# A change to a kernel

A Trainium2 kernel in raw Bass. Each change is traced through the code before it is run; then its result is given, and at the end why.

## The inputs

From the reference program:

~~~python
D_MODEL = 1024
BATCH = 1
SEQ = 256
DEPTH = 1
DEC_BATCH = 1
DEC_SEQ = 64
PAST_LEN = 128
CHUNK = 64
LEFT_CHUNKS = 8
ATT_WINDOW = LEFT_CHUNKS * CHUNK
BAND = ATT_WINDOW + CHUNK
N_HEADS = 16
HEAD_DIM = 64
D_ATT = N_HEADS * HEAD_DIM
MAX_REL = 128
N_REL = 2 * MAX_REL + 1
D_CONV = D_MODEL
CONV_WIDTH = 31
N_EXPERTS = 32
TOP_K = 4
D_EXPERT = D_MODEL
SWIGLU_LIMIT = 7.0
SWIGLU_ALPHA = 1.702
MOE_BLOCK = 128
LN_EPS = 1e-5
NEG_INF = -1e30
DN_ALPHA = (2 * DEPTH) ** 0.25
DN_BETA = (8 * DEPTH) ** -0.25
C_IN = 3 * D_ATT + 2 * D_CONV + 2 * D_MODEL
SPLITS = (D_ATT, 2 * D_ATT, 3 * D_ATT, 3 * D_ATT + D_CONV, 3 * D_ATT + 2 * D_CONV,
          3 * D_ATT + 2 * D_CONV + D_MODEL)
kernel_name = 'streaming_band_attn_conformer_conv_moe'
~~~

The reference program's inputs, by name, type and shape:

~~~text
x_prompt: float32 [1, 256, 1024]
x_sample: float32 [1, 64, 1024]
cache_k: float32 [1, 1, 128, 16, 64]
cache_v: float32 [1, 1, 128, 16, 64]
state_conv: float32 [1, 1, 30, 1024]
w_in: float32 [1, 1024, 7168]
b_in: float32 [1, 7168]
rel_bias: float32 [1, 16, 257]
w_att_o: float32 [1, 1024, 1024]
w_dw: float32 [1, 31, 1024]
b_dw: float32 [1, 1024]
conv_ln_g: float32 [1, 1024]
conv_ln_b: float32 [1, 1024]
w_pw: float32 [1, 1024, 1024]
w_out: float32 [1, 1024, 1024]
b_out: float32 [1, 1024]
ln1_g: float32 [1, 1024]
ln1_b: float32 [1, 1024]
w_router: float32 [1, 1024, 32]
b_router: float32 [1, 32]
w_gate: float32 [1, 32, 1024, 1024]
b_gate: float32 [1, 32, 1024]
w_up: float32 [1, 32, 1024, 1024]
b_up: float32 [1, 32, 1024]
w_down: float32 [1, 32, 1024, 1024]
b_down: float32 [1, 32, 1024]
ln2_g: float32 [1, 1024]
ln2_b: float32 [1, 1024]
~~~

## The kernel

This version passes the check below. Parts that the changes do not touch are left out, as marked.

~~~python
from contextlib import ExitStack
import concourse.bass as bass
from concourse import mybir
ALU = mybir.AluOpType
ACT = mybir.ActivationFunctionType
AXX = mybir.AxisListType.X
F32 = mybir.dt.float32
BF16 = mybir.dt.bfloat16
F16 = mybir.dt.float16
I32 = mybir.dt.int32
U32 = mybir.dt.uint32
P = 128
D = 1024
KC = D // P
NP_, NS_ = 256, 64
T = NP_ + NS_
TT = [(0, 128), (128, 128), (256, 64)]
H, HD = 16, 64
PAIRS = H // 2
PAST = 128
KW = 31
HALO = KW - 1
UEXT = 384
US = HALO + NP_ + HALO
CONVN = NP_ + HALO + NS_
E = 32
TOPK = 4
SLOTS = 32
Q = P // SLOTS
MAXB = T // SLOTS
MAXREL = 128
NREL = 2 * MAXREL + 1
REV = 384
ALPHA = 2.0 ** 0.25
EPS = 1e-5
LIMIT = 7.0
SW_ALPHA = 1.702
SCALE = HD ** -0.5
NEG = -1e30
def encoder_step(nc, x_prompt, x_sample, cache_k, cache_v, state_conv, w_in, b_in, rel_bias, w_att_o,
# ... lines 41 to 43 left out
    rev_dram = nc.dram_tensor("rev_bias", [H, REV], F32, kind="Internal").ap()
    def rows(ap):
        return ap[0].rearrange("(c p) n -> p c n", p=P)
    w_in_v = rows(w_in).rearrange("p c (b s n) -> p c b s n", s=2, n=512)
# ... lines 48 to 56 left out
    with ctx:
        WB = KC * D
        S0 = 6 * WB
        SB = ctx.enter_context(nc.sbuf_tensor("SB", [P, S0 + 7995], F32))
        PS = ctx.enter_context(nc.psum_tensor("PS", [P, 8, 512], F32))
        def view(off, *dims, rows=P):
            n = 1
            for d in dims:
                n *= d
            ap = SB[0:rows, off:off + n]
            if len(dims) == 2:
                ap = ap.rearrange("p (a b) -> p a b", a=dims[0])
            if len(dims) == 3:
                ap = ap.rearrange("p (a b c) -> p a b c", a=dims[0], b=dims[1])
            return ap
        def view16(off, dt, *dims, rows=P):
            n = 1
            for d in dims:
                n *= d
            ap = SB[0:rows, off:off + (n + 1) // 2].bitcast(dt)
            if len(dims) == 2:
                ap = ap.rearrange("p (a b) -> p a b", a=dims[0])
            if len(dims) == 3:
                ap = ap.rearrange("p (a b c) -> p a b c", a=dims[0], b=dims[1])
            return ap
        wbuf = [view(i * WB, KC, D) for i in range(6)]
        WG, WU, WD = (wbuf[2], wbuf[0]), (wbuf[1], wbuf[5]), (wbuf[4], wbuf[3])
# ... lines 84 to 104 left out
        x1T = view(3 * WB + 3072, KC, T)
        ln1g_half, ln1b_half = (view(3 * WB + 6144 + i * 512, 512) for i in range(2))
# ... lines 107 to 124 left out
        xs = view(S0, 2560)
        yacc = view(S0 + 2560, 2560)
# ... lines 127 to 130 left out
        ysb = view(M0 + 768, 256)
        scat = view(M0 + 1024, T)
        bias = [view16(M0 + o, BF16, Q, 256, rows=96) for o in (1344, 2362)]
        ident = view(M0 + 1856, P)
# ... lines 135 to 143 left out
        sel = view(M0 + 2208, 3, SLOTS)
# ... lines 145 to 157 left out
        rstd = view(sm + 42, 3)
# ... lines 159 to 191 left out
        def sem(name):
            if name not in sems:
                sems[name] = ctx.enter_context(nc.semaphore(name))
            return sems[name]
        def apart(eng):
            eng.wait_ge(sem("tables_done"), 1)
        def load_halves(eng, buf, src, name, used=None, count=None):
            step = src.shape[1] // 2
            for h in range(2):
                if used is not None:
                    eng.wait_ge(sem(used[h]), count)
                eng.dma_start(buf[:, 4 * h:4 * h + 4, :], src[:, step * h:step * h + step, :]).then_inc(sem(f"{name}_{h}"), 16)
        def weights(v, e):
            return v[bass.ds(e, 1)].rearrange("a p c n -> p (a c) n")
        def by_chunk(row):
            return row.rearrange("p (b c) -> p c b", c=KC)
        def x_part(tt, half):
            if tt < 2:
                return xs[:, D * tt + 512 * half:D * tt + 512 * half + 512]
            return xs[64 * half:64 * half + 64, 2 * D:2 * D + 512]
        block = ctx.enter_context(nc.Block())
        @block.sync
        def _(sp):
            for tt in range(2):
                sp.dma_start(xtok[:, tt, :], x_prompt[0, P * tt:P * tt + P, :]).then_inc(sem(f"x{tt}_in"), 16)
            sp.dma_start(xtok[0:NS_, 2, :], x_sample[0]).then_inc(sem("x2_in"), 16)
            for k in range(4):
                c = slice(2 * k, 2 * k + 2)
                sp.dma_start(ring[0][:, c, :], w_in_v[:, c, 3, 0, :]).then_inc(sem(f"piece{k}" if k < 3 else "ring0"), 16)
            sp.dma_start(ring[1], w_in_v[:, :, 3, 1, :]).then_inc(sem("ring1"), 16)
            sp.dma_start(ck_tok, ck_v).then_inc(sem("ck_in"), 16)
            sp.dma_start(cv_tok, cv_v).then_inc(sem("cv_in"), 16)
            sp.dma_start(bv_bc, b_in[:, 2 * D:3 * D].broadcast_to([P, D])).then_inc(sem("bv_in"), 16)
            sp.dma_start(bout_bc, b_out.broadcast_to([P, D])).then_inc(sem("bout_in"), 16)
            for part in range(3):
                for which, b in enumerate((b_gate, b_up)):
                    sp.dma_start(raw[32 * part:32 * part + 32, which, :], b[0]).then_inc(sem("bias_in"), 16)
            for k in range(Q):
                sp.dma_start(ysb[32 * k:32 * k + 32, :], b_down[0, :, 256 * k:256 * k + 256]).then_inc(sem("bdown_in"), 16)
            def group(s, src, user, count):
                sp.wait_ge(sem(user), count)
                sp.dma_start(ring[s], src).then_inc(sem(f"ring{s}"), 16)
            with sp.Fori(1, 4) as i:
                for s in range(2):
# ... lines 236 to 246 left out
            def bias_rows(k):
                return bass.AP(tensor=rev_dram.tensor, offset=k * (H // 2) * REV, ap=[[1, P], [REV, H // 2], [1, 2 * P]])
# ... lines 249 to 262 left out
            sp.wait_ge(sem("bias_ready"), 1)
            sp.dma_start(ln1g_bc, ln1_g.broadcast_to([P, D])).then_inc(sem("ln1_in"), 16)
            sp.dma_start(ln1b_bc, ln1_b.broadcast_to([P, D])).then_inc(sem("ln1_in"), 16)
            for half in range(2):
                r, c = slice(64 * half, 64 * half + 64), slice(512 * half, 512 * half + 512)
                sp.dma_start(ln1g_half[r], ln1_g[:, c].broadcast_to([64, 512])).then_inc(sem("ln1_in"), 16)
                sp.dma_start(ln1b_half[r], ln1_b[:, c].broadcast_to([64, 512])).then_inc(sem("ln1_in"), 16)
            sp.dma_start(wr, rows(w_router)).then_inc(sem("wr_in"), 16)
            sp.dma_start(br_bc, b_router.broadcast_to([P, E])).then_inc(sem("wr_in"), 16)
            for s in range(2):
                group(s, w_out_v[:, :, s, :], "ao_mm", 4 * (s + 1))
# ... lines 274 to 280 left out
            sp.wait_ge(sem("out_mm"), 3)
            load_halves(sp, WG[1], wg_v[1], "wg1")
            sp.wait_ge(sem("k_out"), 32)
            load_halves(sp, WU[1], wu_v[1], "wu1")
            sp.wait_ge(sem("v_out"), 32)
            sp.wait_ge(sem("logit_mm"), 2)
            load_halves(sp, WD[1], wd_v[1], "wd1")
            sp.wait_ge(sem("tables_done"), 1)
            with sp.Fori(1, E // 2) as q:
                for par in range(2):
                    used = sp.value_load(tbl[0:1, bass.ds(q * 2 + (par - 1), 1)], min_val=1, max_val=200)
                    e = sp.value_load(order[0:1, bass.ds(q * 2 + par, 1)], min_val=0, max_val=E - 1)
                    load_halves(sp, WG[par], weights(wg_v, e), f"wg{par}", ["gate_half", "gate_done"], used)
                    load_halves(sp, WU[par], weights(wu_v, e), f"wu{par}", ["up_half", "up_done"], used)
                    load_halves(sp, WD[par], weights(wd_v, e), f"wd{par}", ["down_half", "down_done"], used)
            used = sp.value_load(tbl[0:1, E - 1:E], min_val=1, max_val=200)
            sp.wait_ge(sem("gate_done"), used)
            sp.dma_start(WG[0][:, 0, :], ln2_g.broadcast_to([P, D])).then_inc(sem("ln2_in"), 16)
            sp.dma_start(WG[0][:, 1, :], ln2_b.broadcast_to([P, D])).then_inc(sem("ln2_in"), 16)
            for half in range(2):
                r, c = slice(64 * half, 64 * half + 64), slice(512 * half, 512 * half + 512)
                sp.dma_start(WG[0][r, 5, 0:512], ln2_g[:, c].broadcast_to([64, 512])).then_inc(sem("ln2_in"), 16)
                sp.dma_start(WG[0][r, 6, 0:512], ln2_b[:, c].broadcast_to([64, 512])).then_inc(sem("ln2_in"), 16)
            for tt in range(2):
                sp.wait_ge(sem(f"y{tt}_ready"), 1)
                sp.dma_start(y_prompt[0, P * tt:P * tt + P, :], WG[0][:, 2 + tt, :]).then_inc(sem("y_out"), 16)
            sp.wait_ge(sem("y2_ready"), 1)
            for half in range(2):
                sp.dma_start(y_sample[0, :, 512 * half:512 * half + 512], WG[0][64 * half:64 * half + 64, 4, 0:512]).then_inc(sem("y_out"), 16)
            sp.wait_ge(sem("y_out"), 64)
            sp.wait_ge(sem("kv_out"), 32)
            sp.wait_ge(sem("conv_out"), 32)
        @block.gpsimd
        def _(pool):
            n = [0]
            def link(ins):
                n[0] += 1
                ins.then_inc(sem("pool_chain"), 1)
                pool.wait_ge(sem("pool_chain"), n[0])
            pool.sem_inc(sem("proj_evac"), 4)
            pool.sem_inc(sem("yadd"), 3)
            for name in ("gsig", "h_ready", "y_sb", "hT_ready", "bc_mm", "gath_mm", "sel_ready"):
                pool.sem_inc(sem(name), 1)
            link(pool.memset(ident, 0.0))
            pool.affine_select(ident, ident, pattern=[[-1, P]], compare_op=ALU.not_equal, fill=1.0,
                               base=0, channel_multiplier=1).then_inc(sem("ident_ready"), 1)
            pool.memset(mean_w, 1.0 / D).then_inc(sem("consts"), 1)
            pool.memset(eps_c, EPS).then_inc(sem("consts"), 1)
            pool.memset(uext[:, :, 0:HALO], 0.0).then_inc(sem("uext_zero"), 1)
            pool.iota(iota, [[1, E]], base=0, channel_multiplier=0,
                      allow_small_or_imprecise_dtypes=True).then_inc(sem("iota_ready"), 1)
            pool.iota(slotbase, [[SLOTS, MAXB]], base=0, channel_multiplier=0,
                      allow_small_or_imprecise_dtypes=True).then_inc(sem("iota_ready"), 1)
            pool.wait_ge(sem("ident_ready"), 1)
            pool.wait_ge(sem("iota_ready"), 2)
            for g in range(Q):
                s = slice(32 * g, 32 * g + 32)
                pool.tensor_copy(onehot[s, :], ident[s, s]).then_inc(sem("onehot_ready"), 1)
                pool.wait_ge(sem("onehot_ready"), g + 1)
            pool.wait_ge(sem("xT_mm"), KC)
            pool.wait_ge(sem("bout_in"), 16)
            for tt, (_, r) in enumerate(TT):
                link(pool.tensor_scalar(xtok[0:r, tt, :], xtok[0:r, tt, :], ALPHA, None, ALU.mult))
                pool.tensor_tensor(xtok[0:r, tt, :], xtok[0:r, tt, :], bout_bc[0:r], ALU.add).then_inc(sem("xr_ready"), 1)
# ... lines 345 to 362 left out
            link(pool.tensor_tensor(sel0, rank[:, :, 0:1].broadcast_to([P, 3, SLOTS]),
                                    iota.rearrange("p (a s) -> p a s", a=1).broadcast_to([P, 3, SLOTS]), ALU.subtract))
            pool.tensor_scalar(sel0, sel0, 0.0, None, ALU.is_equal).then_inc(sem("sel0_ready"), 1)
            pool.wait_ge(sem("tables_done"), 1)
            with pool.Fori(0, E) as k:
# ... lines 368 to 370 left out
                with pool.Fori(0, blocks) as b:
# ... lines 372 to 383 left out
                    pool.wait_ge(sem("sel_off"), i + 1)
                    pool.tensor_scalar(sel, sel, 0.0, None, ALU.is_equal).then_inc(sem("sel_ready"), 1)
                    pool.wait_ge(sem("bc_mm"), i + 1)
                    pool.wait_ge(sem("sel_ready"), i + 2)
# ... lines 388 to 393 left out
            pool.wait_ge(sem("sel_ready"), total + 1)
            pool.tensor_tensor(sel, sel, sel, ALU.subtract).then_inc(sem("sel_ready"), 1)
            pool.wait_ge(sem("ln2_in"), 96)
            pool.wait_ge(sem("unit2"), 1)
            pool.tensor_tensor(WG[0][:, 2, :], WG[0][:, 2, :], WG[0][:, 1, :], ALU.add).then_inc(sem("y0_ready"), 1)
        @block.scalar
        def _(act):
# ... lines 401 to 411 left out
            act.wait_ge(sem("par_ready"), 1)
            def tile(i, s, t, dst, func, col):
                act.wait_ge(sem("proj_mm"), i * 8 + (s * 4 + t + 1))
                c = s * 4 + t
                act.activation(dst[:, bass.ds(c, 1), :].rearrange("p a n -> p (a n)"), PS[:, t, 0:T], func,
                               bias=parT[:, bass.ds(col + c, 1)]).then_inc(sem("proj_evac"), 1)
            for i, (dst, func, col) in enumerate([(ua, ACT.Identity, 24), (ub, ACT.Sigmoid, 32),
# ... lines 419 to 422 left out
                if i == 0:
                    for c in range(KC):
                        act.wait_ge(sem("proj_mm"), c + 1)
                        act.activation(dst[:, c, :], PS[:, c, 0:T], func, bias=parT[:, col + c:col + c + 1]).then_inc(sem("proj_evac"), 1)
                    continue
                with act.Fori(0, 2) as s:
# ... lines 429 to 455 left out
            def exps(j):
                pr = probs[j % 2]
                act.wait_ge(sem("scores_ready"), j + 1)
                k = 6 * (j % 2)
                for a, (o, w) in enumerate([(0, 256), (256, 256), (512, 128), (640, 128), (768, 192)]):
                    ins = act.activation(pr[:, o:o + w], pr[:, o:o + w], ACT.Exp, bias=nmax[:, k + a:k + a + 1],
                                         accum_out=psumr[:, k + a:k + a + 1])
                ins.then_inc(sem("exp_done"), 1)
            def evac_p(j):
                pt = pT[j % 2]
                act.wait_ge(sem("p_mm"), j + 1)
                if j == 0:
                    act.wait_ge(sem("conv_out"), 32)
                act.copy(pt[:, 0:512], PS[:, 3, :])
                act.copy(pt[:, 512:896], PS[:, 4, 0:384])
                act.copy(pt[0:64, 896:1024], PS[0:64, 4, 384:512]).then_inc(sem("pT_ready"), 1)
            def evac_o(j):
                act.wait_ge(sem("o_mm"), j + 1)
                act.copy(oT[:, j, :], PS[:, 5, 0:T]).then_inc(sem("o_ready"), 1)
# ... lines 475 to 481 left out
            for b in range(6):
                tt, half = b // 2, b % 2
                r = TT[tt][1]
                act.wait_ge(sem("ktok_mm"), b + 1)
                act.copy(ktok[0:r, tt, half * 512:half * 512 + 512], PS[0:r, 4 + b % 4, :]).then_inc(sem("ktok_ready"), 1)
            def std1(tt):
                r = P
                act.wait_ge(sem("var1"), tt + 1)
                act.activation(rstd[0:r, tt:tt + 1], mv[0:r, tt, 1:2], ACT.Sqrt, bias=eps_c[0:r]).then_inc(sem("std1"), 1)
            def turned_x1(tt):
                act.wait_ge(sem("x1T_mm"), tt + 1)
                act.copy(x1T[:, :, P * tt:P * tt + P], PS[:, 2 * tt:2 * tt + 2, :].rearrange("p b (c n) -> p (b c) n", c=4))\
                   .then_inc(sem("x1T_a"), 1)
# ... lines 495 to 510 left out
            with act.Fori(0, total) as i:
# ... lines 512 to 514 left out
                act.wait_ge(sem("down_done"), i + 1)
                act.copy(ysb, PS[:, 2, 256:512]).then_inc(sem("y_sb"), 1)
            for tt in range(3):
                act.wait_ge(sem("var2"), tt + 1)
                act.activation(rstd[:, tt:tt + 1], mv[:, tt, 1:2], ACT.Sqrt, bias=eps_c).then_inc(sem("std2"), 1)
                if tt == 0:
                    act.wait_ge(sem("scaled2"), 1)
                    act.wait_ge(sem("rstd2"), 1)
                    act.activation(WG[0][:, 2, :], WG[0][:, 2, :], ACT.Copy, scale=rstd[:, 0:1]).then_inc(sem("unit2"), 1)
        @block.vector
        def _(dve):
            n = [0]
            def link(ins):
                n[0] += 1
                ins.then_inc(sem("dve_chain"), 1)
                dve.wait_ge(sem("dve_chain"), n[0])
# ... lines 531 to 546 left out
            for c in range(KC):
                dve.wait_ge(sem("proj_evac"), 4 + 8 + c + 1)
                dve.tensor_tensor(uext[:, c, HALO:HALO + NP_], ua[:, c, 0:NP_], ub[:, c, 0:NP_], ALU.mult).then_inc(sem("u_ready"), 1)
                dve.tensor_tensor(uext[:, c, US:US + NS_], ua[:, c, NP_:T], ub[:, c, NP_:T], ALU.mult).then_inc(sem("u_ready"), 1)
            dve.wait_ge(sem("iota_ready"), 2)
            dve.wait_ge(sem("onehot_ready"), Q)
# ... lines 553 to 569 left out
            dve.wait_ge(sem("mean_mm"), 1)
            def over_chunks(ap, n):
                return ap.rearrange("p (a n) -> p a n", a=1).broadcast_to([P, KC, n])
            dve.tensor_tensor(zc[:, :, 0:NP_], yc[:, :, 0:NP_], over_chunks(PS[:, 4, 0:NP_], NP_),
# ... lines 574 to 577 left out
            def values(s, tt):
                dve.wait_ge(sem("v_mm"), [(0, 0), (0, 1), (0, 2), (1, 0), (1, 1)].index((s, tt)) + 1)
                for s in range(2) if tt == 2 else [s]:
                    c = slice(512 * s, 512 * s + 512)
                    r = slice(0, P) if tt < 2 else slice(64 * s, 64 * s + 64)
                    dve.tensor_tensor(vtok[0:TT[tt][1], tt, c], PS[r, 2 * s + tt if tt < 2 else 6, :], bv_bc[r, c], ALU.add)\
                       .then_inc(sem("v_ready"), 1)
# ... lines 585 to 593 left out
            values(1, 1)
            def bias_cols(ap, b0, w):
                top = 2 * P - 1 - b0
                return ap[:, :, top:top - w:-1] if top >= w else ap[:, :, top::-1]
# ... lines 598 to 619 left out
            def normalise(j):
                pr = probs[j % 2]
                k = 6 * (j % 2)
                dve.wait_ge(sem("exp_done"), j + 1)
                link(dve.reciprocal(rsum[:, k:k + 5], psumr[:, k:k + 5]))
                for a, (o, n, w) in enumerate([(0, 2, 256), (512, 2, 128), (768, 1, 192)]):
                    v = pr[:, o:o + n * w].rearrange("p (h k) -> p h k", h=n)
                    ins = dve.tensor_tensor(v, v, rsum[:, k + 2 * a:k + 2 * a + n].rearrange("p (h a) -> p h a", a=1)
                                            .broadcast_to([P, n, w]), ALU.mult)
                ins.then_inc(sem("probs_ready"), 1)
# ... lines 630 to 645 left out
            def unit(tt, n):
                dve.wait_ge(sem("std1"), tt + 1)
                link(dve.reciprocal(rstd[:, tt:tt + 1], rstd[:, tt:tt + 1]))
            def norm1(tt):
                v = xtok[:, tt, :]
                w = v.rearrange("p (s n) -> p s n", s=2)
                dve.wait_ge(sem("out_mm"), tt + 1)
                dve.tensor_tensor(w, w, PS[:, 2 * tt:2 * tt + 2, :], ALU.add).then_inc(sem("x1_pre"), 1)
                dve.wait_ge(sem("x1_pre"), tt + 1)
                for s in range(2):
                    ins = dve.bn_stats(stats[:, tt, 6 * s:6 * s + 6], v[:, 512 * s:512 * s + 512])
                link(ins)
                dve.bn_aggr(mv[:, tt, :], stats[:, tt, :]).then_inc(sem("var1"), 1)
                dve.wait_ge(sem("var1"), tt + 1)
                dve.wait_ge(sem("ln1_in"), 96)
                dve.scalar_tensor_tensor(v, v, mv[:, tt, 0:1], ln1g_bc, ALU.subtract, ALU.mult)
                unit(tt, P)
                dve.scalar_tensor_tensor(xs[:, D * tt:D * tt + D], v, rstd[:, tt:tt + 1], ln1b_bc, ALU.mult, ALU.add)\
                   .then_inc(sem("x1_ready"), 1)
            def halves_aggregated(done):
                link(dve.tensor_copy(stats[0:64, 2, 6:12], stats[64:128, 2, 0:6]))
                link(dve.bn_aggr(mv[0:64, 2, :], stats[0:64, 2, :]))
                dve.tensor_copy(mv[64:128, 2, :], mv[0:64, 2, :]).then_inc(sem(done), 1)
                dve.wait_ge(sem(done), 3)
            def norm1_small():
                v = xtok[:, 2, 0:512]
                dve.wait_ge(sem("out_mm"), 3)
                dve.tensor_tensor(v, v, PS[:, 4, :], ALU.add).then_inc(sem("x1_pre"), 1)
                dve.wait_ge(sem("x1_pre"), 3)
                link(dve.bn_stats(stats[:, 2, 0:6], v))
                halves_aggregated("var1")
                dve.scalar_tensor_tensor(v, v, mv[:, 2, 0:1], ln1g_half, ALU.subtract, ALU.mult)
                unit(2, P)
                dve.scalar_tensor_tensor(xs[:, 2 * D:2560], v, rstd[:, 2:3], ln1b_half, ALU.mult, ALU.add).then_inc(sem("x1_ready"), 1)
            for tt in range(2):
                norm1(tt)
            norm1_small()
            dve.wait_ge(sem("x1_ready"), 3)
            dve.wait_ge(sem("wr_in"), 32)
            def largest(tiles, bank):
                n = tiles.stop - tiles.start
                link(dve.tensor_tensor(lg[:, tiles, :], PS[:, bank, 0:n * E].rearrange("p (t e) -> p t e", t=n),
                                       br_bc.rearrange("p (a e) -> p a e", a=1).broadcast_to([P, n, E]), ALU.add))
                for tt in range(tiles.start, tiles.stop):
                    ins = dve.max(top8[:, tt, :], lg[:, tt, :])
                link(ins)
                dve.tensor_scalar(ntop[:, tiles], top8[:, tiles, 0], -1.0, None, ALU.mult).then_inc(sem("top_ready"), 1)
            def shares(tiles):
                n = tiles.stop - tiles.start
                for tt in range(tiles.start, tiles.stop):
                    ins = dve.max_index(idx8[:, tt, :], top8[:, tt, :], lg[:, tt, :])
                link(ins)
                at = slice(TOPK * tiles.start, TOPK * tiles.stop)
                link(dve.tensor_copy(idxf[:, at].rearrange("p (t k) -> p t k", t=n), idx8[:, tiles, 0:TOPK]))
                def by_expert(v):
                    return v.rearrange("p (k a) -> p k a", a=1).broadcast_to([P, n * TOPK, E])
                terms = term[:, tiles, :, :].rearrange("p t k e -> p (t k) e")
                link(dve.tensor_tensor(terms, iota.rearrange("p (a e) -> p a e", a=1).broadcast_to([P, n * TOPK, E]),
                                       by_expert(idxf[:, at]), ALU.is_equal))
                dve.wait_ge(sem("e4_ready"), tiles.stop)
                link(dve.reciprocal(rs4[:, tiles], ssum[:, tiles]))
                link(dve.tensor_tensor(e4[:, tiles, :], e4[:, tiles, :],
                                       rs4[:, tiles].rearrange("p (t a) -> p t a", a=1).broadcast_to([P, n, TOPK]), ALU.mult))
                link(dve.tensor_tensor(terms, terms, by_expert(e4[:, tiles, :].rearrange("p t k -> p (t k)")), ALU.mult))
                link(dve.tensor_tensor(term[:, tiles, 0:2, :], term[:, tiles, 0:2, :], term[:, tiles, 2:4, :], ALU.add))
                link(dve.tensor_tensor(gates[:, tiles, :], term[:, tiles, 0, :], term[:, tiles, 1, :], ALU.add))
                dve.tensor_scalar(chosen[:, tiles, :], gates[:, tiles, :], 0.0, None, ALU.is_gt).then_inc(sem("chosen_ready"), 1)
            dve.wait_ge(sem("v_out"), 32)
            dve.wait_ge(sem("x1T_mm"), 3)
            for half in range(2):
                ins = dve.tensor_copy(x1T[:, 4 * half:4 * half + 4, NP_:T], PS[:, 4 + 3 * half, 0:256].rearrange("p (c n) -> p c n", c=4))
            ins.then_inc(sem("x1T_d"), 1)
            dve.wait_ge(sem("logit_mm"), 1)
            largest(slice(0, 2), 5)
            shares(slice(0, 2))
            link(dve.tensor_copy(tie, iota[0:E, 0:E]))
            link(dve.memset(tie[:, 0:1], -1e6))
            link(dve.memset(tie[:, 1:2], 1e6))
            dve.tensor_copy(above_at[:, 0:E:3], iota[0:E, 0:11])
            dve.tensor_scalar(above_at[:, 2:E:3], iota[0:E, 0:10], -2.0, float(E - 3), ALU.mult, ALU.add)
            link(dve.tensor_scalar(above_at[:, 1:E:3], iota[0:E, 0:11], -2.0, float(E - 2), ALU.mult, ALU.add))
            link(dve.memset(above_at[:, 1:2], float(E - 1)))
            link(dve.memset(above_at[:, E - 1:E], float(E - 2)))
            link(dve.memset(one_r, 1.0))
            link(dve.memset(starts, 0.0))
            dve.wait_ge(sem("logit_mm"), 2)
            largest(slice(2, 3), 6)
            shares(slice(2, 3))
            dve.wait_ge(sem("rank_mm"), 1)
            dve.wait_ge(sem("chosen_ready"), 2)
            link(dve.tensor_tensor(rank, PS[:, 7, 0:3 * E].rearrange("p (t e) -> p t e", t=3), chosen, ALU.mult))
            dve.tensor_scalar(rank, rank, -1.0, None, ALU.add).then_inc(sem("rank_ready"), 1)
            total_row = PS[0:E, 7, 3 * E:4 * E]
            dve.scalar_tensor_tensor(key, total_row, 64.0, tie, ALU.mult, ALU.subtract)
            link(dve.tensor_tensor(diag[:, 1, :], total_row, ident[0:E, 0:E], ALU.mult))
            dve.tensor_tensor(diag[:, 2, :], iota[0:E, 0:E], ident[0:E, 0:E], ALU.mult)
            link(dve.tensor_tensor(diag[:, 0, :], key, ident[0:E, 0:E], ALU.mult))
            link(dve.tensor_reduce(cols, diag, AXX, ALU.add))
            link(dve.tensor_scalar(key, key, cols[:, 0:1], None, ALU.is_gt))
            link(dve.tensor_reduce(above, key, AXX, ALU.add))
            dve.tensor_scalar(at_place, above_at, above, None, ALU.is_equal).then_inc(sem("at_place_ready"), 1)
            dve.wait_ge(sem("order_mm"), 1)
            dve.tensor_copy(order, PS[0:1, 6, E:2 * E])
            link(dve.tensor_copy(cnt, PS[0:1, 6, 0:E]))
            link(dve.tensor_tensor(above_n, cnt.rearrange("p (e a) -> p e a", a=1).broadcast_to([1, E, MAXB]),
                                   slotbase[0:1].rearrange("p (a b) -> p a b", a=1).broadcast_to([1, E, MAXB]), ALU.is_gt))
            link(dve.tensor_reduce(nb, above_n, AXX, ALU.add))
            link(dve.tensor_scalar(nb, nb, 1.0, None, ALU.max))
            link(dve.tensor_tensor_scan(starts[:, 1:E + 1], one_r, nb, 0.0, ALU.mult, ALU.add))
            dve.tensor_copy(nblk, nb)
            dve.tensor_copy(tbl, starts)
            link(dve.scalar_tensor_tensor(three, starts[:, 1:E:2], 256.0, starts[:, 0:E:2], ALU.mult, ALU.add))
            link(dve.scalar_tensor_tensor(three, starts[:, 2:E + 2:2], 65536.0, three, ALU.mult, ALU.add))
            dve.tensor_copy(tbl3, three).then_inc(sem("tables_done"), 1)
            dve.wait_ge(sem("tables_done"), 1)
            def turn_x():
                dve.transpose(xg, by_chunk(PS[:, 3, 0:256])).then_inc(sem("xg_ready"), 1)
            dve.wait_ge(sem("gath_mm"), 2)
            turn_x()
            dve.wait_ge(sem("gT_mm"), 1)
            dve.tensor_copy(scat, PS[:, 4, 0:T]).then_inc(sem("scat_ready"), 1)
            link(dve.tensor_scalar(yacc, xs, ALPHA, None, ALU.mult))
            def add_tile(i, tt):
                dve.wait_ge(sem("comb_mm"), i * 3 + (tt + 1))
                if tt < 2:
                    y = yacc[:, D * tt:D * tt + D].rearrange("p (q n) -> p q n", q=Q)
                    ps = PS[:, 4:8, 0:256]
                else:
                    y = yacc[:, 2 * D:2 * D + 512].rearrange("p (b n) -> p b n", b=2)
                    ps = PS[:, 4:6, 0:256]
                dve.scalar_tensor_tensor(y, ps, gcol[:, tt:tt + 1], y, ALU.mult, ALU.add).then_inc(sem("yadd"), 1)
            with dve.Fori(0, E) as k:
                first = dve.value_load(tbl[0:1, bass.ds(k, 1)], min_val=0, max_val=200)
                blocks = dve.value_load(nblk[0:1, bass.ds(k, 1)], min_val=1, max_val=MAXB)
                e = dve.value_load(order[0:1, bass.ds(k, 1)], min_val=0, max_val=E - 1)
                with dve.Fori(0, blocks) as b:
                    i = first + b
                    dve.wait_ge(sem("gate_done"), i + 1)
                    dve.tensor_scalar(PS[:, 0, 0:256], PS[:, 0, 0:256], LIMIT, None, ALU.min).then_inc(sem("gmin"), 1)
                    dve.wait_ge(sem("sig"), i + 1)
                    dve.tensor_tensor(tin, tin, PS[:, 0, 0:256], ALU.mult).then_inc(sem("gsig"), 1)
                    add_tile(i, 0)
                    dve.wait_ge(sem("up_done"), i + 1)
                    dve.tensor_scalar(PS[:, 1, 0:256], PS[:, 1, 0:256], LIMIT, -LIMIT, ALU.min, ALU.max).then_inc(sem("upc"), 1)
                    dve.wait_ge(sem("gsig"), i + 2)
# ... lines 791 to 802 left out
                    dve.wait_ge(sem("tables_done"), 1)
                    dve.tensor_scalar(scat[:, 0:256], PS[:, 0, 256:512], slotcol[:, bass.ds(b, 1)], None, ALU.is_equal)
                    dve.tensor_scalar(scat[:, 256:T], PS[:, 1, 256:256 + NS_], slotcol[:, bass.ds(b, 1)], None, ALU.is_equal)\
                       .then_inc(sem("scat_ready"), 1)
                    dve.wait_ge(sem("gcol_set"), i + 1)
            total = dve.value_load(tbl[0:1, E:E + 1], min_val=1, max_val=200)
            def var2(tt):
                dve.wait_ge(sem("yadd"), total * 3 + (4 + tt))
                for s in range(2):
                    ins = dve.bn_stats(stats[:, tt, 6 * s:6 * s + 6], yacc[:, D * tt + 512 * s:D * tt + 512 * s + 512])
                link(ins)
                dve.bn_aggr(mv[:, tt, :], stats[:, tt, :]).then_inc(sem("var2"), 1)
                dve.wait_ge(sem("var2"), tt + 1)
            def scaled2(tt):
                dve.scalar_tensor_tensor(WG[0][:, 2 + tt, :], yacc[:, D * tt:D * tt + D], mv[:, tt, 0:1], WG[0][:, 0, :],
                                         ALU.subtract, ALU.mult).then_inc(sem("scaled2"), 1)
            def rstd2(tt):
                dve.wait_ge(sem("std2"), tt + 1)
                dve.reciprocal(rstd[:, tt:tt + 1], rstd[:, tt:tt + 1]).then_inc(sem("rstd2"), 1)
            add_tile(total, 0)
            var2(0)
            dve.wait_ge(sem("comb_mm"), total * 3 + 2)
            y1 = yacc[:, D:2 * D].rearrange("p (q n) -> p q n", q=Q)
            dve.scalar_tensor_tensor(y1, PS[:, 0:4, 0:256], gcol[:, 1:2], y1, ALU.mult, ALU.add).then_inc(sem("yadd"), 1)
            dve.wait_ge(sem("ln2_in"), 96)
            scaled2(0)
            rstd2(0)
# ... lines 830 to 834 left out
            dve.wait_ge(sem("rstd2"), 2)
            dve.scalar_tensor_tensor(WG[0][:, 3, :], WG[0][:, 3, :], rstd[:, 1:2], WG[0][:, 1, :], ALU.mult, ALU.add).then_inc(sem("y1_ready"), 1)
            y2 = yacc[:, 2 * D:2 * D + 512]
            dve.wait_ge(sem("yadd"), total * 3 + 6)
# ... lines 839 to 843 left out
            dve.wait_ge(sem("rstd2"), 3)
            dve.scalar_tensor_tensor(v, v, rstd[:, 2:3], WG[0][:, 6, 0:512], ALU.mult, ALU.add).then_inc(sem("y2_ready"), 1)
        @block.tensor
        def _(pe):
            def tr(out, in_):
                k = in_.shape[0]
                return pe.transpose(out, in_, ident[0:k, 0:k])
# ... lines 851 to 860 left out
            def channels(s, wait_bank):
                for t in range(4):
                    wait_bank(t)
                    for c in range(KC):
                        ins = pe.matmul(PS[:, t, 0:T], ring[s][:, c, P * t:P * t + P], xT[:, c, :],
                                        start=(c == 0), stop=(c == KC - 1))
                    ins.then_inc(sem("proj_mm"), 1)
            def proj(i):
                for s in range(2):
                    pe.wait_ge(sem(f"ring{s}"), i * 16 + 16)
                    channels(s, lambda t: pe.wait_ge(sem("proj_evac"), i * 8 + (4 * s + t + 1)))
            for c in range(KC):
                if c % 2 == 0:
                    pe.wait_ge(sem(f"piece{c // 2}" if c < 6 else "ring0"), 16)
                    pe.wait_ge(sem("xT_even"), max(c // 2 + 1, 2))
                else:
# ... lines 877 to 916 left out
            pe.wait_ge(sem("convout_ready"), 4)
            pe.matmul(PS[:, 4, 0:CONVN], mean_w, y_sum, start=True, stop=True).then_inc(sem("mean_mm"), 1)
            def values(s, tt):
                t0, r = TT[tt]
                for c in range(KC):
                    if tt < 2:
                        ins = pe.matmul(PS[:, 2 * s + tt, :], xT[:, c, t0:t0 + r], ring[s][:, c, :],
                                        start=(c == 0), stop=(c == KC - 1))
                    else:
                        for s in range(2):
                            ins = pe.matmul(PS[64 * s:64 * s + 64, 6, :], xT[:, c, t0:t0 + r], ring[s][:, c, :],
                                            start=(c == 0), stop=(c == KC - 1))
                ins.then_inc(sem("v_mm"), 1)
# ... lines 930 to 933 left out
            pe.wait_ge(sem("sq_summed"), 1)
            pe.matmul(PS[:, 5, 0:T], mean_w, sq_sum, start=True, stop=True).then_inc(sem("var_mm"), 1)
            pe.wait_ge(sem("ring1"), 16 * 7)
            values(0, 2)
            values(1, 0)
            values(1, 1)
            def scores(j):
# ... lines 941 to 953 left out
                ins.then_inc(sem("score_mm"), 1)
            def pointwise(j, part):
                s, t = j // 4, j % 4
                if part == 0:
                    if t == 0:
                        pe.wait_ge(sem(f"ring{s}"), 16 * 8)
                    if j >= 2:
                        pe.wait_ge(sem("pw_evac"), j - 1)
                for c in range(4 * part, 4 * part + 4):
                    ins = pe.matmul(PS[:, 6 + j % 2, 0:T], ring[s][:, c, P * t:P * t + P], zc[:, c, :],
                                    start=(c == 0), stop=(c == KC - 1))
                if part == 1:
                    ins.then_inc(sem("pw_mm"), 1)
            def transpose_probs(j):
                pr = probs[j % 2]
                pe.wait_ge(sem("probs_ready"), j + 1)
                if j >= 1:
                    pe.wait_ge(sem("pT_ready"), j)
                for h in range(2):
                    for kt in range(2):
                        tr(PS[:, 3, (2 * h + kt) * P:(2 * h + kt) * P + P], pr[:, 256 * h + P * kt:256 * h + P * kt + P])
                    tr(PS[:, 4, P * h:P * h + P], pr[:, 512 + P * h:512 + P * h + P])
                tr(PS[:, 4, 256:384], pr[:, 768:896])
                tr(PS[0:64, 4, 384:512], pr[:, 896:960]).then_inc(sem("p_mm"), 1)
# ... lines 978 to 1021 left out
            for b in range(6):
                tt, half = b // 2, b % 2
                t0, r = TT[tt]
                if b >= 4:
                    pe.wait_ge(sem("ktok_ready"), b - 3)
                for c in range(4):
                    ins = tr(PS[0:r, 4 + b % 4, P * c:P * c + P], kT[:, 4 * half + c, t0:t0 + r])
                ins.then_inc(sem("ktok_mm"), 1)
            pe.wait_ge(sem("mix_ready"), KC)
            for s in range(2):
                pe.wait_ge(sem(f"ring{s}"), 16 * 10)
                for tt in range(2):
                    for c in range(KC):
                        ins = pe.matmul(PS[:, 2 * tt + s, :], mixT[:, c, P * tt:P * tt + P], ring[s][:, c, :],
                                        start=(c == 0), stop=(c == KC - 1))
                    if s == 1:
                        ins.then_inc(sem("out_mm"), 1)
            pe.wait_ge(sem("ktok_ready"), 6)
            for c in range(KC):
                for s in range(2):
                    ins = pe.matmul(PS[64 * s:64 * s + 64, 4, :], mixT[:, c, NP_:T], ring[s][:, c, :], start=(c == 0), stop=(c == KC - 1))
            ins.then_inc(sem("out_mm"), 1)
            def turn_x1(tt):
                r = TT[tt][1]
                pe.wait_ge(sem("x1_ready"), tt + 1)
                for c in range(KC):
                    src = x_part(tt, c // 4)[:, P * (c % 4):P * (c % 4) + P]
                    o = 64 * (c // 4) if tt == 2 else 0
                    out = PS[:, 2 * tt + c // 4, P * (c % 4):P * (c % 4) + P] if tt < 2 else PS[:, 4 + 3 * (c // 4), 64 * (c % 4):64 * (c % 4) + 64]
                    ins = pe.transpose(out, src, ident[o:o + r, o:o + r])
                ins.then_inc(sem("x1T_mm"), 1)
            def logits(tt):
                t0, r = TT[tt]
                for c in range(KC):
                    for o in range(0, P, r):
                        ins = pe.matmul(PS[o:o + r, 5 + tt // 2, E * (tt % 2):E * (tt % 2) + E], x1T[:, c, t0:t0 + r], wr[:, c, :],
                                        start=(c == 0), stop=(c == KC - 1))
                return ins
            turn_x1(0)
            turn_x1(1)
            pe.wait_ge(sem("wr_in"), 32)
            pe.wait_ge(sem("x1T_a"), 1)
            logits(0)
            turn_x1(2)
            pe.wait_ge(sem("x1T_a"), 2)
# ... lines 1067 to 1071 left out
            def ranked(out, tt):
                m = TT[tt][1]
                for s in range(tt + 1):
                    r = TT[s][1]
                    for o in range(0, P, m):
                        w = ones16[0:r, 0:m] if s < tt else tri[0:r, 0:m]
                        ins = pe.matmul(out[o:o + m], w, chosen[0:r, s, :], start=(s == 0), stop=(s == tt))
                return ins
            for tt in range(2):
                ranked(PS[:, 7, E * tt:E * tt + E], tt)
            pe.wait_ge(sem("chosen_ready"), 2)
            ranked(PS[:, 7, 2 * E:3 * E], 2)
            for s, (_, r) in enumerate(TT):
                ins = pe.matmul(PS[:, 7, 3 * E:4 * E], ones16[0:r], chosen[0:r, s, :], start=(s == 0), stop=(s == 2))
            ins.then_inc(sem("rank_mm"), 1)
            pe.wait_ge(sem("rank_ready"), 1)
            for tt, (t0, r) in enumerate(TT):
                ins = tr(PS[0:E, 5, t0:t0 + r], rank[0:r, tt, :])
            ins.then_inc(sem("rankT_mm"), 1)
            for tt, (t0, r) in enumerate(TT):
                for q in range(Q):
                    ins = pe.matmul(PS[32 * q:32 * q + 32, 4, t0:t0 + r], gates[0:r, tt, :], ident[0:r, 0:r], start=True, stop=True)
            ins.then_inc(sem("gT_mm"), 1)
            pe.wait_ge(sem("at_place_ready"), 1)
            for k in range(2):
                ins = pe.matmul(PS[0:1, 6, E * k:E * k + E], cols[:, 1 + k:2 + k], at_place, start=True, stop=True)
            ins.then_inc(sem("order_mm"), 1)
            def gather(sel):
                for tt in range(3):
                    for q in range(Q):
                        k = slice(256 * (q % 2), 256 * (q % 2) + 256)
                        r = slice(0, P) if tt < 2 else slice(64 * (q // 2), 64 * (q // 2) + 64)
                        ins = pe.matmul(PS[32 * q:32 * q + 32, 3, 0:256], sel[r, tt, :], x_part(tt, q // 2)[:, k],
                                        start=(tt == 0), stop=(tt == 2))
                ins.then_inc(sem("gath_mm"), 1)
            def gate_or_up(bank, buf, loaded, count, which, half, done, hot_count=None):
                for c in range(KC):
                    if c % 4 == 0:
                        pe.wait_ge(sem(f"{loaded}_{c // 4}"), count)
                    if c == 4 and hot_count is not None:
                        pe.wait_ge(sem("hot_ready"), hot_count)
                    for q in range(Q):
                        ins = pe.matmul(PS[32 * q:32 * q + 32, bank, 0:256], xg[:, c, :],
                                        buf[:, c, 256 * q:256 * q + 256], start=(c == 0), stop=False)
                    if c == KC // 2 - 1:
                        ins.then_inc(sem(half), 1)
                for q in range(Q):
                    ins = pe.matmul(PS[32 * q:32 * q + 32, bank, 0:256], hot[:, 0:1].broadcast_to([96, SLOTS]), bias[which][:, q, :],
                                    start=False, stop=True)
                ins.then_inc(sem(done), 1)
            def combine(i, tt, bank=4):
                for q in range(Q):
                    r = slice(32 * q, 32 * q + 32)
                    if tt < 2:
                        out = PS[:, bank + q, 0:256]
                    else:
                        out = PS[64 * (q // 2):64 * (q // 2) + 64, 4 + q % 2, 0:256]
                    ins = pe.matmul(out, scat[r, TT[tt][0]:sum(TT[tt])], ysb[r, :], start=True, stop=True)
                ins.then_inc(sem("comb_mm"), 1)
            pe.wait_ge(sem("sel0_ready"), 1)
            gather(sel0)
            pe.wait_ge(sem("tables_done"), 1)
            pe.wait_ge(sem("bias_ready"), 1)
            pe.wait_ge(sem("bdown_in"), 64)
            pe.wait_ge(sem("rankT_ready"), 1)
            with pe.Fori(0, E // 2) as q:
                three = pe.value_load(tbl3[0:1, bass.ds(q, 1)], min_val=0, max_val=200 * 65793)
                starts = [three & 255, (three >> 8) & 255, three >> 16]
                for par in range(2):
                    with pe.Fori(starts[par], starts[par + 1]) as i:
                        pe.wait_ge(sem("xg_ready"), i + 1)
                        pe.wait_ge(sem("gsig"), i + 1)
                        pe.wait_ge(sem("scat_ready"), i + 1)
                        gate_or_up(0, WG[par], f"wg{par}", q * 16 + 16, 0, "gate_half", "gate_done", i * 2 + 2)
                        pe.wait_ge(sem("y_sb"), i + 1)
                        pe.wait_ge(sem("yadd"), i * 3 + 3)
# ... lines 1148 to 1152 left out
                        pe.wait_ge(sem("sel_ready"), i + 3)
                        gather(sel)
                        pe.wait_ge(sem("h_ready"), i + 2)
                        who = hot16[:, 0:1].broadcast_to([E, P])
                        pe.matmul(PS[:, 0, 256:512], who, rankT[:, 0:256], start=True, stop=True)
                        pe.matmul(PS[:, 1, 256:256 + NS_], who, rankT[:, 256:T], start=True, stop=True).then_inc(sem("bc_mm"), 1)
                        pe.wait_ge(sem("yadd"), i * 3 + 5)
                        combine(i, 2)
# ... lines 1161 to 1180 left out
_INS = ["x_prompt", "x_sample", "cache_k", "cache_v", "state_conv", "w_in", "b_in", "rel_bias", "w_att_o",
        "w_dw", "b_dw", "conv_ln_g", "conv_ln_b", "w_pw", "w_out", "b_out", "ln1_g", "ln1_b", "w_router",
        "b_router", "w_gate", "b_gate", "w_up", "b_up", "w_down", "b_down", "ln2_g", "ln2_b"]
_OUTS = [(1, 256, 1024), (1, 64, 1024), (1, 1, 256, 16, 64), (1, 1, 256, 16, 64), (1, 1, 30, 1024),
         (1, 1, 128, 16, 64), (1, 1, 128, 16, 64), (1, 1, 30, 1024)]
def kernel(**inputs):
# ... lines 1187 to 1193 left out
    for name in _INS:
        a = _np.ascontiguousarray(inputs[name])
        arrays[f"in_{name}_dram"] = a
        args.append(nc.dram_tensor(f"in_{name}_dram", a.shape, _mybir.dt.from_np(a.dtype), kind="ExternalInput").ap())
    for i, shape in enumerate(_OUTS):
        args.append(nc.dram_tensor(f"out_{i}_dram", shape, _mybir.dt.float32, kind="ExternalOutput").ap())
# ... lines 1200 to 1203 left out
~~~

## The check

Each version is built for the chip and then run in the instruction-level simulator with its race detector on. The run must end, and the outputs must be finite and agree with the reference within bounds. A version can fail by a data race, a semaphore race, a deadlock, NaN or inf, wrong values, a read of memory that it has not written, or a refusal by the build. The simulator fills memory that was never written with NaN and refuses most reads of bytes that still belong to an earlier tile.

## Change 1, to the kernel above

~~~diff
--- before.py
+++ after.py
@@ -205,10 +205,12 @@
             return v[bass.ds(e, 1)].rearrange("a p c n -> p (a c) n")
         def by_chunk(row):
             return row.rearrange("p (b c) -> p c b", c=KC)
-        def x_part(tt, half):
+        def split(row):
+            return row.rearrange("p (q h m) -> p q h m", q=Q, h=2)
+        def x_cols(tt, c):
             if tt < 2:
-                return xs[:, D * tt + 512 * half:D * tt + 512 * half + 512]
-            return xs[64 * half:64 * half + 64, 2 * D:2 * D + 512]
+                return xs[:, D * tt + P * c:D * tt + P * c + P]
+            return xs[64 * (c % 2):64 * (c % 2) + 64, 2 * D + P * (c // 2):2 * D + P * (c // 2) + P]
         block = ctx.enter_context(nc.Block())
         @block.sync
         def _(sp):
@@ -298,15 +300,17 @@
             sp.dma_start(WG[0][:, 0, :], ln2_g.broadcast_to([P, D])).then_inc(sem("ln2_in"), 16)
             sp.dma_start(WG[0][:, 1, :], ln2_b.broadcast_to([P, D])).then_inc(sem("ln2_in"), 16)
             for half in range(2):
-                r, c = slice(64 * half, 64 * half + 64), slice(512 * half, 512 * half + 512)
-                sp.dma_start(WG[0][r, 5, 0:512], ln2_g[:, c].broadcast_to([64, 512])).then_inc(sem("ln2_in"), 16)
-                sp.dma_start(WG[0][r, 6, 0:512], ln2_b[:, c].broadcast_to([64, 512])).then_inc(sem("ln2_in"), 16)
+                r = slice(64 * half, 64 * half + 64)
+                for k, row in ((5, ln2_g), (6, ln2_b)):
+                    sp.dma_start(WG[0][r, k, 0:512].rearrange("p (q m) -> p q m", q=Q),
+                                 split(row)[:, :, half, :].broadcast_to([64, Q, P])).then_inc(sem("ln2_in"), 16)
             for tt in range(2):
                 sp.wait_ge(sem(f"y{tt}_ready"), 1)
                 sp.dma_start(y_prompt[0, P * tt:P * tt + P, :], WG[0][:, 2 + tt, :]).then_inc(sem("y_out"), 16)
             sp.wait_ge(sem("y2_ready"), 1)
             for half in range(2):
-                sp.dma_start(y_sample[0, :, 512 * half:512 * half + 512], WG[0][64 * half:64 * half + 64, 4, 0:512]).then_inc(sem("y_out"), 16)
+                sp.dma_start(split(y_sample[0])[:, :, half, :],
+                             WG[0][64 * half:64 * half + 64, 4, 0:512].rearrange("p (q m) -> p q m", q=Q)).then_inc(sem("y_out"), 16)
             sp.wait_ge(sem("y_out"), 64)
             sp.wait_ge(sem("kv_out"), 32)
             sp.wait_ge(sem("conv_out"), 32)
@@ -676,7 +680,15 @@
                 halves_aggregated("var1")
                 dve.scalar_tensor_tensor(v, v, mv[:, 2, 0:1], ln1g_half, ALU.subtract, ALU.mult)
                 unit(2, P)
-                dve.scalar_tensor_tensor(xs[:, 2 * D:2560], v, rstd[:, 2:3], ln1b_half, ALU.mult, ALU.add).then_inc(sem("x1_ready"), 1)
+                for half in range(2):
+                    k = slice(64 * half, 64 * half + 64)
+                    for h in range(2):
+                        def part(ap):
+                            return ap.rearrange("p (q h m) -> p q h m", q=2, h=2)[:, :, h, :]
+                        ins = dve.scalar_tensor_tensor(
+                            xs[64 * h:64 * h + 64, 2 * D + 256 * half:2 * D + 256 * half + 256].rearrange("p (q m) -> p q m", q=2),
+                            part(v[k]), rstd[k, 2:3], part(ln1b_half[k]), ALU.mult, ALU.add)
+                ins.then_inc(sem("x1_ready"), 1)
             for tt in range(2):
                 norm1(tt)
             norm1_small()
@@ -713,7 +725,7 @@
             dve.wait_ge(sem("v_out"), 32)
             dve.wait_ge(sem("x1T_mm"), 3)
             for half in range(2):
-                ins = dve.tensor_copy(x1T[:, 4 * half:4 * half + 4, NP_:T], PS[:, 4 + 3 * half, 0:256].rearrange("p (c n) -> p c n", c=4))
+                ins = dve.tensor_copy(x1T[:, half:KC:2, NP_:T], PS[:, 4 + 3 * half, 0:256].rearrange("p (c n) -> p c n", c=4))
             ins.then_inc(sem("x1T_d"), 1)
             dve.wait_ge(sem("logit_mm"), 1)
             largest(slice(0, 2), 5)
@@ -771,8 +783,8 @@
                     y = yacc[:, D * tt:D * tt + D].rearrange("p (q n) -> p q n", q=Q)
                     ps = PS[:, 4:8, 0:256]
                 else:
-                    y = yacc[:, 2 * D:2 * D + 512].rearrange("p (b n) -> p b n", b=2)
-                    ps = PS[:, 4:6, 0:256]
+                    y = yacc[:, 2 * D:2 * D + 512].rearrange("p (q m) -> p q m", q=Q)
+                    ps = PS[:, 4:8, 0:P]
                 dve.scalar_tensor_tensor(y, ps, gcol[:, tt:tt + 1], y, ALU.mult, ALU.add).then_inc(sem("yadd"), 1)
             with dve.Fori(0, E) as k:
                 first = dve.value_load(tbl[0:1, bass.ds(k, 1)], min_val=0, max_val=200)
@@ -1045,10 +1057,9 @@
                 r = TT[tt][1]
                 pe.wait_ge(sem("x1_ready"), tt + 1)
                 for c in range(KC):
-                    src = x_part(tt, c // 4)[:, P * (c % 4):P * (c % 4) + P]
-                    o = 64 * (c // 4) if tt == 2 else 0
-                    out = PS[:, 2 * tt + c // 4, P * (c % 4):P * (c % 4) + P] if tt < 2 else PS[:, 4 + 3 * (c // 4), 64 * (c % 4):64 * (c % 4) + 64]
-                    ins = pe.transpose(out, src, ident[o:o + r, o:o + r])
+                    o = 64 * (c % 2) if tt == 2 else 0
+                    out = PS[:, 2 * tt + c // 4, P * (c % 4):P * (c % 4) + P] if tt < 2 else PS[:, 4 + 3 * (c % 2), 64 * (c // 2):64 * (c // 2) + 64]
+                    ins = pe.transpose(out, x_cols(tt, c), ident[o:o + r, o:o + r])
                 ins.then_inc(sem("x1T_mm"), 1)
             def logits(tt):
                 t0, r = TT[tt]
@@ -1097,12 +1108,14 @@
                 ins = pe.matmul(PS[0:1, 6, E * k:E * k + E], cols[:, 1 + k:2 + k], at_place, start=True, stop=True)
             ins.then_inc(sem("order_mm"), 1)
             def gather(sel):
-                for tt in range(3):
+                for tt in range(2):
                     for q in range(Q):
-                        k = slice(256 * (q % 2), 256 * (q % 2) + 256)
-                        r = slice(0, P) if tt < 2 else slice(64 * (q // 2), 64 * (q // 2) + 64)
-                        ins = pe.matmul(PS[32 * q:32 * q + 32, 3, 0:256], sel[r, tt, :], x_part(tt, q // 2)[:, k],
-                                        start=(tt == 0), stop=(tt == 2))
+                        pe.matmul(PS[32 * q:32 * q + 32, 3, 0:256], sel[:, tt, :], xs[:, D * tt + 256 * q:D * tt + 256 * q + 256],
+                                  start=(tt == 0), stop=False)
+                for q in range(Q):
+                    for h in range(2):
+                        ins = pe.matmul(PS[32 * q:32 * q + 32, 3, P * h:P * h + P], sel[64 * h:64 * h + 64, 2, :], x_cols(2, 2 * q + h),
+                                        start=False, stop=(h == 1))
                 ins.then_inc(sem("gath_mm"), 1)
             def gate_or_up(bank, buf, loaded, count, which, half, done, hot_count=None):
                 for c in range(KC):
@@ -1120,13 +1133,14 @@
                                     start=False, stop=True)
                 ins.then_inc(sem(done), 1)
             def combine(i, tt, bank=4):
-                for q in range(Q):
-                    r = slice(32 * q, 32 * q + 32)
-                    if tt < 2:
-                        out = PS[:, bank + q, 0:256]
-                    else:
-                        out = PS[64 * (q // 2):64 * (q // 2) + 64, 4 + q % 2, 0:256]
-                    ins = pe.matmul(out, scat[r, TT[tt][0]:sum(TT[tt])], ysb[r, :], start=True, stop=True)
+                for h in range(2 if tt == 2 else 1):
+                    for q in range(Q):
+                        r = slice(32 * q, 32 * q + 32)
+                        if tt < 2:
+                            ins = pe.matmul(PS[:, bank + q, 0:256], scat[r, P * tt:P * tt + P], ysb[r, :], start=True, stop=True)
+                        else:
+                            ins = pe.matmul(PS[64 * h:64 * h + 64, bank + q, 0:P], scat[r, NP_:T], ysb[r, P * h:P * h + P],
+                                            start=True, stop=True)
                 ins.then_inc(sem("comb_mm"), 1)
             pe.wait_ge(sem("sel0_ready"), 1)
             gather(sel0)
~~~

### Trace

1. Hunks in order, no judgement yet.
 - Helpers: `x_part` goes. `split` and `x_cols` arrive. Sample chunk c now lies in `xs` on partitions 64*(c%2).., columns 2D+128*(c//2)...
 - sync: ln2 rows 5 and 6 of `WG[0]` and the `y_sample` stores use 4x128 patterns (`ln2_in`, `y_out`).
 - `norm1_small`: one write of `xs` becomes four.
 - x1T copy: `x1T[:, half:KC:2, NP_:T]` from banks 4 and 7.
 - `add_tile`, tt=2: reads `PS[:, 4:8, 0:P]` instead of banks 4:6.
 - `turn_x1`: banks 4+3*(c%2) for tt=2.
 - `gather`: tt=2 becomes eight N=128 matmuls into bank 3.
 - `combine`: tt=2 becomes eight N=128 matmuls into banks bank+q.

2. Helpers. For tt<2, `xs[:, D*tt+P*c : +P]` equals the old slice `x_part(tt, c//4)[:, P*(c%4)..]`. Every printed use of `x_part` (`turn_x1`, `gather`) is rewritten.

3. ln2 loads. `split(ln2_g)` is [1,4,2,128]; indexing `half` gives [1,4,128], broadcast to [64,4,128]. The target `WG[0][r, k, 0:512]` split by q is [64,4,128]. For half=1, q=2 it takes columns 128*5.., which is chunk 5, and `x_cols(2,5)` sits on partitions 64.. at position 2. The increments are two full rows plus 2x2 loads, 6*16=96, matching `wait_ge(sem("ln2_in"), 96)`.

4. Stores. `split(y_sample[0])[:, :, half, :]` is [64,4,128], as is the source. Two stores per half-pair plus two prompt stores make 64 on `y_out`.

5. `norm1_small`. `v` keeps the old layout: partitions 64*half hold columns 512*half... For half=0, h=0 the source is columns 0..127 and 256..383 (chunks 0 and 2), going to partitions 0-63 at 2D+0 and 2D+128: `x_cols(2,0)` and `x_cols(2,2)`. For half=0, h=1: chunks 1 and 3 to partitions 64-127, same columns. For half=1, h=1: chunks 5 and 7, to 2D+256 and 2D+384. The four writes tile all 128x512 elements, so nothing is left unwritten. Both SBUF tensor inputs and the pointer scalar start at partition 64*half, so no instruction has inputs in different quadrants; only the output moves, and the passing code already moves 64 partitions in `stats`. Operands are [64,2,128] throughout.

6. Is one increment enough for four instructions? The increment is on the last one, and the Trainium skill's PSUM page says VectorE's queue is strict FIFO. `x1_ready` still reaches 3, and `dve.wait_ge(sem("x1_ready"), 3)` follows before VectorE reads `xs` into `yacc`. The `part` closure is called at once with the current h.

7. `turn_x1(2)`. c=0: rows 0-63, identity [0:64,0:64], bank 4 columns 0..63. c=1: rows 64-127, identity [64:128,64:128], bank 7 columns 0..63. c=7: bank 7 columns 192..255. The two row tiles write different banks. The copy puts bank 4+3*half block j into x1T chunk half+2j: bank 7 block 3 goes to chunk 7. Correct, and the banks and waits are the same as before.

8. `combine(i, 2)`. Row tile q writes bank 4+q only: h=0 on partitions 0-63 from ysb columns 0..127, h=1 on partitions 64-127 from columns 128..255. ysb block q column 128h is chunk 2q+h, which is partition half h, position q, matching `y` [P,4,128] and `ps` [P,4,128]. No bank takes two row tiles.

9. Are banks 6 and 7, new for tt=2, free? `pe.wait_ge(sem("yadd"), i * 3 + 5)` precedes it. With the initial 3, the value 3i+5 comes after the tt=1 add, the last reader of banks 4:8. On i=0 that is 5. The next `combine(i+1,0)` waits for 3(i+1)+3 = 3i+6, after the tt=2 add. The closing combine for tt=2 is in left-out lines; its bank argument cannot be seen.

10. `gather`, values first. tt=0 starts quadrant q of bank 3 over columns 0..255, tt=1 accumulates, then h=0 adds to columns 0..127 and h=1 to 128..255 with `start=False`. Written bits are set by tt=0, so both add. `sel[64h:64h+64, 2, :]` has valid ranks in both halves, since `ranked` writes both for tt=2. The row partitions of sel and `x_cols(2, 2q+h)` both start at 64h. Columns 0..127 never see `stop=True`; the skill says `last_mm` has no observable effect, and the stop on h=1 lies in the same bank and quadrant. Values are right if the writes are ordered.

11. Are those writes ordered? For q=0, h=0 uses array rows 0-63 and writes `PS[0:32, 3, 0:128]`; the very next instruction, h=1, uses rows 64-127 and writes `PS[0:32, 3, 128:256]`. Different row tiles, same bank 3, same quadrant 0, with no wait between. The skill's PSUM page says different row tiles cannot access the same bank at the same time, that software must synchronise them, and that two TensorE writes from different row tiles of one tiling mode into one bank and quadrant raise the collision at 4 or more fp32 columns. These have 128. Disjoint columns do not help. Completion order on TensorE does not help either: the tensor page has matmuls of distinct row groups running concurrently.

12. Did the earlier code do this? Its tt=2 gather used `r = slice(64 * (q // 2), ...)`: quadrants 0 and 1 took rows 0-63, quadrants 2 and 3 took rows 64-127, so each quadrant of bank 3 saw one row tile. The old `combine` and both `turn_x1` versions likewise keep row tiles apart by bank or quadrant; `turn_x1` spends bank 7 although eight 64-column blocks would fill bank 4 exactly. In the new gather the pair repeats for q=1, 2 and 3, in `gather(sel0)` already, then in every block. The lines of `scores` are partly left out, so whether some passing place pairs row tiles this way cannot be seen.

13. Weighing. The layout, counts, bank reuse and shapes all agree. The one fault found is the unsynchronised pair of row tiles in bank 3, met first at `gather(sel0)`. It would appear as a PSUM bank conflict. The doubt is whether the checker models two row tiles of one engine as concurrent; if it keeps TensorE writes in queue order, the values come out right and the version passes. The forecast is a bank conflict, held with moderate confidence.

Verdict before the run: it fails with a data race (chance of passing: 45 in 100).

### Result

The version failed with a data race.

~~~text
PsumBankConflict: PSUM bank conflict (core 0): PE WRITE(PS) and the earlier PE WRITE(PS) both use PSUM bank 3, partitions 0-31, and nothing orders them: the earlier instruction is PE instruction #1001 and engine PE is only synchronized with PE instructions through #975. PSUM collision: two Tensor Engine matmuls from different row tiles (stationary operands at SBUF partitions 0 and 64, tiling mode 64x32) write the same PSUM bank quadrant (partitions 0-31 and 0-31) without ordering. The PE array runs different row tiles of one tiling mode concurrently; on trn2 this is NRT error 1004 (PSUM_COLLISION) at 4 or more fp32 columns per matmul and silently wrong sums at 1-2 columns.
Prior Instruction I-2955 :  PE Matmult out=[dt.float32@PS_set+1536:[[4096, 32], [1, 128]]] in=[dt.float32@SB_set+51200:[[57147, 64], [1, 128]], dt.float32@SB_set+53984:[[57147, 64], [1, 32]]] start_tensor_calc=False stop_tensor_calc=False tile_size=(64, 32) tile_position=(0, 0) 
Current Instruction I-2956 :  PE Matmult out=[dt.float32@PS_set+1664:[[4096, 32], [1, 128]]] in=[dt.float32@SB_set+3708608:[[57147, 64], [1, 128]], dt.float32@SB_set+3711392:[[57147, 64], [1, 32]]] start_tensor_calc=False stop_tensor_calc=True tile_size=(64, 32) tile_position=(64, 0) 
~~~

## Trying a fix

Step 11 found this fault. PE #1001 (I-2955) is `gather(sel0)`, q=0, h=0, from SBUF partition 0. I-2956 is h=1, from partition 64. Both write bank 3, partitions 0-31, and PE is synchronized only through #975. A completion wait must separate the two row tiles.

~~~diff
--- before.py
+++ after.py
@@ -1108,13 +1108,16 @@
                 ins = pe.matmul(PS[0:1, 6, E * k:E * k + E], cols[:, 1 + k:2 + k], at_place, start=True, stop=True)
             ins.then_inc(sem("order_mm"), 1)
-            def gather(sel):
+            def gather(sel, count):
                 for tt in range(2):
                     for q in range(Q):
                         pe.matmul(PS[32 * q:32 * q + 32, 3, 0:256], sel[:, tt, :], xs[:, D * tt + 256 * q:D * tt + 256 * q + 256],
                                   start=(tt == 0), stop=False)
-                for q in range(Q):
-                    for h in range(2):
+                for h in range(2):
+                    for q in range(Q):
                         ins = pe.matmul(PS[32 * q:32 * q + 32, 3, P * h:P * h + P], sel[64 * h:64 * h + 64, 2, :], x_cols(2, 2 * q + h),
                                         start=False, stop=(h == 1))
+                    if h == 0:
+                        ins.then_inc(sem("gath_half"), 1)
+                        pe.wait_ge(sem("gath_half"), count)
                 ins.then_inc(sem("gath_mm"), 1)
             def gate_or_up(bank, buf, loaded, count, which, half, done, hot_count=None):
@@ -1144,5 +1147,5 @@
                 ins.then_inc(sem("comb_mm"), 1)
             pe.wait_ge(sem("sel0_ready"), 1)
-            gather(sel0)
+            gather(sel0, 1)
             pe.wait_ge(sem("tables_done"), 1)
             pe.wait_ge(sem("bias_ready"), 1)
@@ -1166,5 +1169,5 @@
                         combine(i, 1)
                         pe.wait_ge(sem("sel_ready"), i + 3)
-                        gather(sel)
+                        gather(sel, i + 2)
                         pe.wait_ge(sem("h_ready"), i + 2)
                         who = hot16[:, 0:1].broadcast_to([E, P])
~~~

All four h=0 matmuls now finish before the first h=1 matmul. The new count is 1 after `gather(sel0)` and i + 2 in block i, and `gath_mm` still rises once per gather. Risks are a left-out call of `gather` with the old signature, one more semaphore, and a hidden fault in the closing tt=2 combine. The printed banks and counts agree, so passing is likely. Chance of passing: 83 in 100.

The patched version passed the check.

The run confirms that the wait on `gath_half` orders the two row tiles and that the counts 1 and i + 2 fit; the patched version was not run on a chip. It cures the fault and keeps the parity layout of the change. It gives up the overlap of the h=0 matmuls with the h=1 matmuls, also where they write different quadrants. No other printed place shows the same slip.

## Why change 1 failed

The rule is in the Trainium skill's PSUM page: different row tiles of one tiling mode may not write one bank and quadrant at the same time, and software must order them. Disjoint columns do not help. Before the change, `r = slice(64 * (q // 2), 64 * (q // 2) + 64)` gave each quadrant one row half at tt=2. A chip would be harmed too: error 1004 is measured for such writes at four or more fp32 columns.

The trace in hindsight. The forecast was right. Step 11 decided it, and step 12 rightly showed that the earlier `gather` gave each quadrant one row half at tt=2. The result settles step 13's doubt: the checker does treat two row tiles of one engine as concurrent. Step 9 left the closing `combine` for tt=2 open because its lines are left out; the patched version passed with those lines as they stand.

To carry over. When a change splits a matmul's contraction into partition halves, list for each PSUM bank and 32-partition quadrant the start partitions of the stationary operands written to it; two different row tiles of one tiling mode there need ordering, even on disjoint columns.
